# A change to a kernel

A Trainium2 kernel in raw Bass. Each change is traced through the code before it is run; then its result is given, and at the end why.

## The inputs

From the reference program:

~~~python
D_MODEL = 1024
BATCH = 1
SEQ = 256
DEPTH = 2
HEAD_DIM = 64
CONV_CH = 512
CONV_K = 3
FOX_HEADS = 8
FOX_WIDTH = FOX_HEADS * HEAD_DIM
EVEN_IN = 3 * CONV_CH + 3 * FOX_WIDTH + FOX_HEADS
Q_BLOCK = 128
NSA_GROUPS = 4
NSA_HPG = 4
NSA_HEADS = NSA_GROUPS * NSA_HPG
NSA_WIDTH = NSA_HEADS * HEAD_DIM
NSA_KV = NSA_GROUPS * HEAD_DIM
CMP_LEN = 32
CMP_STRIDE = 16
SLC_LEN = 64
SLC_TOPN = 16
WINDOW = 512
SLC_QCHUNK = 16
ODD_IN = NSA_WIDTH + 6 * NSA_KV + 3 * NSA_HEADS
REL_BUCKETS = 32
REL_MAX_DIST = 128
PEER_HEADS = 8
PEER_NKEYS = 128
PEER_EXPERTS = PEER_NKEYS * PEER_NKEYS
PEER_QDIM = 128
PEER_TOPK = 16
PEER_CHUNK = 128
N_EVEN = (DEPTH + 1) // 2
N_ODD = DEPTH // 2
EPS = 1e-6
NEG_INF = -1e30
FORCE_SCORE = 1e6
N_HEADS = D_MODEL // HEAD_DIM
SWA_Q_HEADS = N_HEADS // 2
SWA_KV_HEADS = max(1, SWA_Q_HEADS // 4)
MOBA_HEADS = N_HEADS - SWA_Q_HEADS
SWA_WIDTH = SWA_Q_HEADS * HEAD_DIM
SWA_KV_WIDTH = SWA_KV_HEADS * HEAD_DIM
MOBA_WIDTH = MOBA_HEADS * HEAD_DIM
def setup_inputs(seed=0):
    out = dict(first_inputs(seed))
    for name, value in second_inputs(seed + 1).items():
        if name != "x":
            out[name + "_2"] = value
    return out
def setup_inputs(seed=0):
    import zlib
    import numpy as np
    out = dict(_drawn_inputs(seed))
    spreads = {}
    factors = {'ada_b': 3.166,
     'even_q_g': 8.0,
     'even_k_g': 8.0,
     'odd_b_gate': 48.79,
     'odd_q_g': 8.0,
     'odd_k_g': 8.0,
     'odd_cmp_pos': 4.393,
     'ada_b_2': 2.764,
     'mix_b_in_2': 5.7,
     'attn_sinks_2': 4.736,
     'group_gain_2': 8.207,
     'rel_table': 4.234}
    for name, (base, spread) in spreads.items():
        noise = np.random.default_rng([zlib.crc32(name.encode()), seed]).standard_normal(out[name].shape)
        drawn = base * np.exp(spread * noise) if base else spread * noise
        out[name] = jnp.asarray(drawn.astype(out[name].dtype))
    for name, factor in factors.items():
        out[name] = (out[name] * factor).astype(out[name].dtype)
    return out
~~~

## The kernel

This version passes the check below. Parts that the changes do not touch are left out, as marked.

~~~python
import math
from contextlib import ExitStack
import numpy as np
import concourse.bass as bass
from concourse import mybir
F32 = mybir.dt.float32
F32R = mybir.dt.float32r
U32 = mybir.dt.uint32
ALU = mybir.AluOpType
ACT = mybir.ActivationFunctionType
AX = mybir.AxisListType
P = 128
S = 256
TT = S // P
D = 1024
KD = D // P
HD = 64
# ... lines 18 to 20 left out
FMAX = 3.0e38
# ... lines 22 to 29 left out
NCMP = 15
# ... lines 31 to 46 left out
NVEC = 30
# ... lines 48 to 74 left out
PHASES = ["mix0", "peer0", "mix1", "peer1", "ffn0", "hyb0", "ffn1", "ffn2", "hyb1", "ffn3"]
# ... lines 76 to 78 left out
def program(nc, xT, par, tab, vrow, cond, ada, stream, out):
    phases = PHASES
    start = {}
    units = 0
    for ph in phases:
# ... lines 84 to 89 left out
    split0, nsplit = {}, 0
    for ph in PHASES:
        split0[ph] = nsplit
# ... lines 93 to 95 left out
    for ph in PHASES:
# ... lines 97 to 101 left out
    for ph in PHASES[4:]:
        norm_no[ph] = k
        k += 2
    with ExitStack() as ctx:
# ... lines 106 to 111 left out
        def sem(name):
            return ctx.enter_context(nc.semaphore(name))
# ... lines 114 to 117 left out
        ps = [ctx.enter_context(nc.psum_tensor(f"ps{i}", [P, 512], F32)) for i in range(8)]
        x = sb("x", [P, KD, S])
        hT = sb("hT", [P, KD, S])
        ring = sb("ring", [P, SLOTS, UNIT])
        mods = sb("mods", [P, NVEC, KD])
        prm = sb("prm", [P, NPAR])
        stat = sb("stat", [P, 2, S])
        acol = sb("acol", [P, KD])
        small = sb("small", [P, 64])
        tok = sb("tok", [P, 48])
        arena = sb("arena", [P, NE, S])
# ... lines 129 to 141 left out
        ident, ones, bd, iota = pc("ident"), pc("ones"), pc("bd"), pc("iota")
        eps = small[:, 0:1]
        sq = cut(KD * S).rearrange("p (a b) -> p a b", a=KD)
# ... lines 145 to 238 left out
        xparts = over("norm_parts", "score", [P, 2, KD, S])
# ... lines 240 to 246 left out
        xt = x[:].rearrange("p a b -> p (a b)").rearrange("p (t d) -> p t d", t=TT)
        yt = gtmp[:].rearrange("p a b -> p (a b)").rearrange("p (t d) -> p t d", t=TT)
        hyb_yt = over("turned_outputs", "score", [P, TT, D], dt=F32)
        junk = sq.rearrange("p a b -> p (a b)").rearrange("p (q n) -> p q n", q=4)
# ... lines 251 to 253 left out
        x_sum, x_half, x_root, x_inv = tok[:, 10:14], tok[:, 14:16], tok[:, 16:18], tok[:, 18:20]
# ... lines 255 to 273 left out
        ada_read = sem("ada_read")
        x_ready = sem("x_ready")
# ... lines 276 to 278 left out
        mid_ready = sem("mid_ready")
        h_ready = sem("h_ready")
# ... lines 281 to 321 left out
        osq_ready = sem("osq_ready")
# ... lines 323 to 332 left out
        y_halved = sem("y_halved")
        y_rooted = sem("y_rooted")
        x_squared = sem("x_squared")
# ... lines 336 to 342 stand in the diff
        y_bank = sem("y_bank")
        pq_ready = sem("pq_ready")
        ps_ready = sem("ps_ready")
# ... lines 346 to 364 left out
        xlo_ready = sem("xlo_ready")
# ... lines 366 to 376 left out
        def late_phase(ph):
            return PHASES.index(ph) >= 4
# ... lines 379 to 388 left out
        def hx(kt):
            return ps[4 + kt // 2][:, kt % 2 * S:(kt % 2 + 1) * S]
# ... lines 391 to 437 left out
        def _(sp):
# ... lines 439 to 470 left out
            for tt in range(TT):
                sp.wait_ge(x_ready, KD * (len(phases) - 1) + 4 * (tt + 1))
                sp.dma_start(out[tt * P:(tt + 1) * P, :], xt[:, tt, :]).then_inc(out_done, 16)
            sp.wait_ge(out_done, 16 * TT)
        @block.tensor
        def _(pe):
            def products(out, unit, rhs, it=0, per=0, m=P, h_from=None, freed=None):
                w = slot_of(unit)
                wait_unit(pe, unit, it, per)
                for kt in range(KD):
                    if h_from is not None:
                        pe.wait_ge(h_ready, h_from + kt + 1)
# ... lines 483 to 486 left out
            def products_split(out, unit, n, xh, xl, it=0, per=0, x_from=None):
                hi, lo = (w.rearrange("p (k n) -> p k n", k=KD) for w in parts_of(unit, n))
                pe.wait_ge(wlo_ready, it * per + (n + 1))
                for kt in range(KD):
                    if x_from is not None and kt % 2 == 0:
                        pe.wait_ge(xlo_ready, x_from + kt // 2 + 1)
# ... lines 493 to 496 left out
            def products_first(banks, unit, n, x_from, h_from):
                parts = [[w.rearrange("p (k n) -> p k n", k=KD) for w in parts_of(unit + e, n + e)] for e in range(3)]
                pe.wait_ge(wlo_ready, n + 2)
                for kt in range(KD):
                    pe.wait_ge(h_ready, h_from + kt + 1)
# ... lines 502 to 511 left out
                for e, (out, (hi, lo)) in enumerate(zip(banks, parts)):
                    for kt in range(KD):
                        if e == 0:
                            pe.wait_ge(xlo_ready, x_from + kt + 1)
# ... lines 516 to 528 left out
            def busy(k, bank=ps[3]):
                for _ in range(k):
                    pe.matmul(bank[:, 0:P], ones, ones, start=True, stop=True)
            def sum_two(no, q):
                pe.wait_ge(sq_ready, 4 * no + q + 1)
                for kt in (2 * q, 2 * q + 1):
                    mm = pe.matmul(ps[0][:, 0:S], ones, sq[:, kt, :], start=(kt == 0), stop=(kt == KD - 1))
                if q == 3:
                    mm.then_inc(ss_ready, 1)
# ... lines 538 to 553 stand in the diff
                    toks = slice(tt * P, (tt + 1) * P)
                    for b in range(2):
                        cols = slice(b * 512, (b + 1) * 512)
# ... lines 557 to 563 left out
            def head_norm(c, bank=ps[3]):
                pe.wait_ge(hn_sq, c + 1)
                pe.wait_ge(hn_std, c + 1)
                pe.matmul(bank[:, 0:S], bd, hsq, start=True, stop=True).then_inc(hn_ss, 1)
            def scores(g, k, inst):
                pe.wait_ge(neg_ready, g + k + 1)
                h = slice(inst["half"] * HD, inst["half"] * HD + HD)
                bank = ps[4 + k % 2]
# ... lines 572 to 585 left out
            def turn(g, k, inst):
                bank, pr = ps[6 + k % 2], prob[:, k % 2]
# ... lines 588 to 643 left out
            def mix0(u):
# ... lines 645 to 706 left out
            def mix1(u):
# ... lines 708 to 721 left out
                def scores1(k):
                    inst, bank = mix1_insts[k], ps[4 + k % 3]
# ... lines 724 to 735 left out
                def turn1(k):
                    bank, pr = ps[4 + k % 3], prob3[k % 3]
# ... lines 738 to 861 left out
            def hyb(ph, l, u):
# ... lines 863 to 910 left out
                        for j in range(2):
                            out_row(j, (0,))
                    attend_pair(g, causal, ((o_read, r + 1),))
# ... lines 914 to 925 stand in the diff
                pe.wait_ge(wlo_ready, n + 19)
# ... lines 927 to 933 stand in the diff
                    pe.wait_ge(ffn_h, it * 4 + (NF * no + c + 1))
                    for w in range(2):
                        products_split(ps[2 * (c % 2) + w][:, 0:S], u + 2 * c + w, n + 2 * c + w,
                                       xparts[:, 0], xparts[:, 1], it, 8)
                pe.wait_ge(ffn_h, NF * no + 2)
                products_first([ps[w][:, 0:S] for w in range(3)], u, n, xlo0[ph], KD * norm_no_h[ph])
                products_split(ps[3][:, 0:S], u + 3, n + 3, xparts[:, 0], xparts[:, 1])
# ... lines 941 to 945 left out
                    pe.wait_ge(hlo_ready, NF * no + f + 1)
                    spread(u + f, n + f, f)
# ... lines 948 to 954 stand in the diff
                def query(hd):
                    products(ps[hd % 2][:, 0:S], u + hd, h, h_from=KD * norm_no_h[ph] if hd == 0 else None)
# ... lines 957 to 978 left out
                def expert_first(k):
# ... lines 980 to 987 left out
                    for kt in range(KD):
                        if kt % 2 == 0:
                            pe.wait_ge(xlo_ready, xlo0[ph] + kt // 2 + 1)
# ... lines 991 to 1032 left out
                if l:
                    for k in range(NE - 8, NE - 2):
                        if k == NE - 6:
                            pe.wait_ge(x_back, 16 * (l + 1))
                            for kt in range(KD):
                                for tt in range(TT):
                                    mm = pe.transpose(ps[2 * tt + kt // 4][:, kt % 4 * P:(kt % 4 + 1) * P],
                                                      x[:, kt, tt * P:(tt + 1) * P], ident)
                            mm.then_inc(x_turned, 1)
                        spread_t(u + k, n + k, a + k, 0, 0, False, False)
                    k = NE - 2
                    pe.wait_ge(wlo_ready, n + k + 2)
# ... lines 1045 to 1051 stand in the diff
                for b in range(2):
                    pe.wait_ge(y_act, b + 1)
                    pe.wait_ge(y_dve, b + 1)
                    for k in range(4 * b, 4 * b + 4):
                        for tt in range(TT):
                            c0 = (k % 2) * S + tt * P
                            mm = pe.transpose(ps[k // 2][:, c0:c0 + P], ysb[:, tt, k * P:(k + 1) * P], ident)
                        if k % 2:
                            mm.then_inc(y_turned, 1)
# ... lines 1061 to 1067 stand in the diff
                    busy(13, ps[4])
                if ph == "mix0":
                    pe.wait_ge(tab_ready, 1)
# ... lines 1071 to 1088 left out
        def _(act):
# ... lines 1090 to 1093 left out
            def have(func):
                act.drain()
                nc.scalar.activation(small[:, 30:31], eps, func)
            def norm_in(no, ph):
                i = phases.index(ph)
                have(ACT.Sqrt)
                for q in range(4):
                    if i:
                        act.wait_ge(x_ready, KD * (i - 1) + 2 * q + 2)
                    nc.scalar.activation(sq[:, 2 * q:2 * q + 2, :], x[:, 2 * q:2 * q + 2, :], ACT.Square).then_inc(sq_ready, 1)
                act.wait_ge(ss_ready, no + 1)
                nc.scalar.activation(stat[:, 0], ps[0][:, 0:S], ACT.Sqrt, bias=eps, scale=1.0 / D).then_inc(std_ready, 1)
                if ph.startswith("peer"):
                    have(ACT.Gelu_apprx_tanh)
            def shift(ph, vec):
# ... lines 1109 to 1133 stand in the diff
                def y_square(k):
                    if ph.startswith("hyb"):
                        act.wait_ge(y_mixed, 4 * int(ph[-1]) + k + 1)
# ... lines 1137 to 1143 left out
                    nc.scalar.activation(junk[:, k, :], y, ACT.Square, accum_out=y_sum[:, k:k + 1]).then_inc(y_squared, 1)
                def y_rooted_of(tt):
                    act.drain()
                    act.wait_ge(y_halved, TT * no + tt + 1)
                    nc.scalar.activation(y_root[:, tt:tt + 1], y_sum[:, 2 * tt + 1:2 * tt + 2], ACT.Sqrt,
                                         bias=y_half[:, tt:tt + 1], scale=1.0 / D).then_inc(y_rooted, 1)
                y_square(0)
# ... lines 1151 to 1166 stand in the diff
                    wait_used(act, unit_last - 3 + min(k, 1))
                    high(start[nxt] + k, split0[nxt] + k)
            def head_norm(c, bank, n=S, b=0, sums=ps[3]):
                nc.scalar.activation(hsq[:, 0:n], bank[:, 0:n], ACT.Square).then_inc(hn_sq, 1)
                act.wait_ge(hn_ss, c + 1)
                nc.scalar.activation(hstd[:, b, 0:n], sums[:, 0:n], ACT.Sqrt, bias=eps, scale=1.0 / HD).then_inc(hn_std, 1)
            def exps(g, k, inst):
# ... lines 1174 to 1176 left out
                for tt in range(TT):
                    cols = slice(tt * NCMP, (tt + 1) * NCMP) if n else (slice(0, P) if tt == 0 else slice(P, TW))
                    a = nc.scalar.activation(prob[:, b, cols], neg[:, b, cols], ACT.Exp, bias=negm[:, b, tt:tt + 1],
                                             scale=-1.0, accum_out=rows[:, b, tt:tt + 1])
# ... lines 1181 to 1199 left out
            def mix0(u):
# ... lines 1201 to 1209 left out
                nc.scalar.activation(ftmp[0:8, 3, :], ftmp[0:8, 2, :], ACT.Ln, bias=1.0).then_inc(logf_act, 1)
# ... lines 1211 to 1237 left out
            def mix1(u):
# ... lines 1239 to 1253 left out
                def exps1(k):
                    act.wait_ge(neg_ready, g + k + 3)
                    b = k % 3
                    for tt in range(TT):
                        cols = slice(tt * NCMP, (tt + 1) * NCMP) if mix1_insts[k]["kind"] == 0 else full_cols(tt)
                        a = nc.scalar.activation(prob3[b][:, cols], neg3[b][:, cols], ACT.Exp, bias=negm3[:, b, tt:tt + 1],
                                                 scale=-1.0, accum_out=rows3[:, b, tt:tt + 1])
# ... lines 1261 to 1268 left out
                def filled(j):
# ... lines 1270 to 1284 left out
                    elif j == 15:
                        act.wait_ge(hn_ss, hn + 9)
                        nc.scalar.activation(hstd[:, 0, 0:2 * NCMP], ps[3][:, 3 * P:3 * P + 2 * NCMP], ACT.Sqrt, bias=eps,
                                             scale=1.0 / HD).then_inc(hn_std, 1)
# ... lines 1289 to 1298 left out
                    elif j in (30, 31):
# ... lines 1300 to 1302 left out
                        nc.scalar.activation(hstd, ps[7 if p else 2][:].rearrange("p (a b) -> p a b", a=2), ACT.Sqrt, bias=eps,
                                             scale=1.0 / HD).then_inc(hn_std, 1)
# ... lines 1305 to 1313 left out
            def hyb(ph, l, u):
# ... lines 1315 to 1329 left out
                def gained(r):
                    chunk = r // 2 + 4 * (r % 2)
# ... lines 1332 to 1334 left out
                for i in range(4):
# ... lines 1336 to 1339 left out
                    nxt = b + 4 if i < 3 else b + 3
# ... lines 1341 to 1376 left out
            def ffn(ph, no, u):
# ... lines 1378 to 1406 left out
            def peer(ph, l, u):
# ... lines 1408 to 1433 left out
                def rows_hot(g, it=0, per=0):
# ... lines 1435 to 1438 left out
                    nc.scalar.activation(hot[:, g % 2, 2, :, :], hot_sq[:, g % 2, 2, :, :], ACT.Relu, bias=1.0,
                                         scale=-1.0).then_inc(hot2_ready, 1)
# ... lines 1441 to 1478 left out
                nc.scalar.activation(cond_late, cond_late, ACT.Silu).then_inc(c_ready, 1)
# ... lines 1480 to 1485 left out
                for k in range(NE - ends, NE - 2):
# ... lines 1487 to 1489 left out
                    if l and k >= NE - 6:
                        if k == NE - 6:
                            act.wait_ge(x_turned, 1)
                            have(ACT.Sqrt)
                        e = k - NE + 6
                        c = nc.scalar.copy(piece_of(xt, e), ps[e][:, :])
                        if e == 3:
                            c.then_inc(xt_ready, 1)
                if l:
# ... lines 1499 to 1512 stand in the diff
                    nc.scalar.copy(ysb[:, 0, b * 512:(b + 1) * 512], ps[4 + b][:]).then_inc(y_act, 1)
            act.wait_ge(setup_done, 1)
            act.wait_ge(c_in, 16)
# ... lines 1516 to 1528 stand in the diff
                elif ph == "mix1":
                    mix1(u)
                elif ph.startswith("peer"):
                    peer(ph, int(ph[-1]), u)
                elif ph.startswith("ffn"):
                    ffn(ph, int(ph[-1]), u)
# ... lines 1535 to 1540 left out
        def _(dve):
            V = nc.vector
            def low(unit, n, it=0, per=0):
                hi, lo = parts_of(unit, n)
                dve.wait_ge(whi_ready, it * per + (n + 1))
                V.tensor_tensor(out=lo, in0=raw_of(unit), in1=hi, op=ALU.subtract).then_inc(wlo_ready, 1)
            def norm_low(ph, xl, xh, freed=None):
                for q in range(4):
# ... lines 1549 to 1553 left out
                    V.tensor_tensor(out=xl[:, 2 * q:2 * q + 2, :], in0=hT[:, 2 * q:2 * q + 2, :],
                                    in1=xh[:, 2 * q:2 * q + 2, :], op=ALU.subtract).then_inc(xlo_ready, 1)
            def norm_in(ph, vec, gain):
# ... lines 1557 to 1561 left out
                for kt in range(KD):
                    V.scalar_tensor_tensor(out=hT[:, kt, :], in0=x[:, kt, :], scalar=acol[:, kt:kt + 1], in1=stat[:, 1],
                                           op0=ALU.mult, op1=ALU.mult).then_inc(mid_ready, 1)
            def gain_of(ph):
                vec = vec_of(ph)
                V.scalar_tensor_tensor(out=acol[:], in0=mods[:, vec + 1, :], scalar=1.0,
                                       in1=pc("pre", KD * ((norm_no[ph] - 4) // 2), KD), op0=ALU.add, op1=ALU.mult)
            def gate_columns(ph):
                hybrid = ph.startswith("hyb")
                V.scalar_tensor_tensor(out=gate_cols[:, int(hybrid)], in0=mods[:, vec_of(ph) + 2, :], scalar=1.0 if hybrid else 0.5,
                                       in1=pc("post", KD * ((norm_no[ph] - 4) // 2), KD), op0=ALU.mult,
                                       op1=ALU.mult).then_inc(gate_made, 1)
# ... lines 1574 to 1597 stand in the diff
                else:
                    wait_used(dve, start[ph] + phase_units(ph) - 1)
            def add_gated(ph):
                nxt = next_ffn(ph)
                for k in range(2):
                    low(start[nxt] + k, split0[nxt] + k)
# ... lines 1604 to 1606 left out
                def gated(k):
                    y_arrived(ph, k)
                    V.tensor_tensor(out=piece_of(yt, k), in0=ps[Y_BANK[k // 2][k % 2]][:, :],
                                    in1=row[:, k % 2 * 512:(k % 2 + 1) * 512], op=ALU.mult)
# ... lines 1611 to 1626 stand in the diff
                more = ph != phases[-1]
                row = row_of(ph)
                nxt = next_ffn(ph)
                gated = hyb_yt if hybrid else yt
                for k in range(2 if nxt else 0):
                    low(start[nxt] + k, split0[nxt] + k)
                dve.wait_ge(*row_arrived(ph))
                def mix(k):
# ... lines 1635 to 1637 left out
                    V.scalar_tensor_tensor(out=piece_of(yt, k), in0=ps[HYB_OUT[1][k // 2][k % 2]][:, :],
                                           scalar=o_inv[:, 2 + k // 2:3 + k // 2], in1=piece_of(yt, k),
                                           op0=ALU.mult, op1=ALU.add).then_inc(y_mixed, 1)
# ... lines 1641 to 1653 left out
                def add(k):
                    V.scalar_tensor_tensor(out=piece_of(xt, k), in0=piece_of(gated, k), scalar=y_inv[:, k // 2:k // 2 + 1],
                                           in1=piece_of(xt, k), op0=ALU.mult, op1=ALU.add).then_inc(x_ready, 2)
                if hybrid:
                    mix(0)
                    dve.drain()
                    gate(0)
                    mix(1)
# ... lines 1662 to 1668 stand in the diff
                    mix(3)
                    y_halved_of(1)
                    add(1)
                    gate(2)
                    dve.drain()
                    gate(3)
# ... lines 1675 to 1682 stand in the diff
                    y_halved_of(1)
# ... lines 1684 to 1698 stand in the diff
                return ps[bank + n // 2][:, (n % 2) * S:(n % 2 + 1) * S]
            def add_plain(ph, vec):
                turned = ph.startswith("peer")
# ... lines 1702 to 1705 left out
                for n in range(KD):
                    if turned:
                        dve.wait_ge(y_turned, 4 * int(ph[-1]) + n // 2 + 1)
                    V.scalar_tensor_tensor(out=x[:, n, :], in0=y_of(n, 0 if turned else 4), scalar=mods[:, vec + 2, n:n + 1], in1=x[:, n, :],
                                           op0=ALU.mult, op1=ALU.add).then_inc(x_ready, 1)
                dve.drain()
            def head_norm(c, out, bank, gcol, n=S, b=0):
# ... lines 1713 to 1716 left out
                V.scalar_tensor_tensor(out=out, in0=bank[:, 0:n], scalar=gcol, in1=hrec[:, 0:n],
                                       op0=ALU.mult, op1=ALU.mult).then_inc(hn_out, 1)
            def lowest(g, k, inst):
                wait_alone(dve, s_ready, g + k + 1)
                b = k % 2
                bank = ps[4 + b]
                first = inst.get("sink", FMAX)
                for tt in range(TT):
                    if inst["kind"] == "cmp":
                        cols = slice(tt * NCMP, (tt + 1) * NCMP)
                        o = (1 - tt) * P + CMP_LEN - 1
                        bias = nb[:, inst["nb"], inst["half"], o:o + 16 * (NCMP - 1) + 1:16]
                    else:
                        cols = slice(0, P) if tt == 0 else slice(P, TW)
                        if inst.get("row"):
                            bias = pc("cmask")[:, cols]
                        else:
                            bias = nb[:, inst["nb"], inst["half"], P:2 * P] if tt == 0 else nb[:, inst["nb"], inst["half"], 0:S]
# ... lines 1735 to 1754 left out
            def take_outputs(pairs, chunk, bank=2):
                dve.wait_ge(o_done, pairs)
                V.tensor_copy(oT[0:HD, chunk, :], ps[bank][0:HD, 0:S])
                V.tensor_copy(oT[HD:P, chunk, :], ps[bank + 1][HD:P, 0:S]).then_inc(o_read, 1)
            def ada_unit(c, k, n, cond_row):
# ... lines 1760 to 1766 left out
                V.tensor_tensor_reduce(out=w, in0=w, in1=cond_row, scale=1.0, scalar=0.0, op0=ALU.mult, op1=ALU.add,
                                       accum_out=vsum[:, c, k:k + 1]).then_inc(ada_used, 1)
            def ada_take(v, c):
                dve.drain()
                V.tensor_tensor(out=mods[:, v, :], in0=vsum[:, c, :],
                                in1=pc("adab").rearrange("p (v k) -> p v k", v=NVEC)[:, v, :], op=ALU.add).then_inc(ada_read, 1)
# ... lines 1773 to 1777 left out
            def mix0(u):
# ... lines 1779 to 1849 left out
            def mix1(u, vec):
# ... lines 1851 to 1867 left out
                def lowest1(k):
                    inst, bank, b = mix1_insts[k], ps[4 + k % 3], k % 3
# ... lines 1870 to 1876 left out
                    for tt in range(TT):
                        if inst["kind"] == 0:
                            cols, bias = slice(tt * NCMP, (tt + 1) * NCMP), nb_cmp[:, c, f, tt, :]
                        else:
                            cols, tile = full_cols(tt), nb4[c % 4]
                            bias = tile[:, f, P:2 * P] if tt == 0 else tile[:, f, 0:S]
# ... lines 1883 to 1906 left out
                V.tensor_scalar(g3[:, 0, :, 0], g3[:, 0, :, 0], pc("rowmask"), None, ALU.mult).then_inc(gate_ready, 1)
# ... lines 1908 to 1926 left out
                for n in range(KD):
                    add_piece(24 + n, ps[n]).then_inc(x_ready, 1)
                dve.drain()
            def hyb(ph, l, u):
                bcol = prm[:, COL["mixb"][0] + 13 * l:COL["mixb"][0] + 13 * l + 13]
                def project(out, bank, col, scale):
                    V.tensor_scalar(out, bank[:, 0:S], col, scale, ALU.add, ALU.mult).then_inc(q_ready, 1)
# ... lines 1934 to 1950 left out
                def gained_low(r):
                    chunk = r // 2 + 4 * (r % 2)
                    dve.wait_ge(og_ready, KD * l + r + 1)
                    V.scalar_tensor_tensor(out=og[:, 1, chunk, :], in0=oT[:, chunk, :], scalar=prm[:, g0 + chunk:g0 + chunk + 1],
                                           in1=og[:, 0, chunk, :], op0=ALU.mult, op1=ALU.subtract).then_inc(og_low, 1)
                for i in range(4):
# ... lines 1957 to 1971 left out
                    wait_used(dve, b + 1)
                    project(ks[:, 0], ps[0], b5[:, i, :], 1.0)
# ... lines 1974 to 1985 stand in the diff
                    take_outputs(r + 1, i + 4)
                gained_low(6)
                gained_low(7)
                u, n = u + 14, n + 11
                low(u + 3, n + 3)
                low(u + 4, n + 4)
                dve.wait_ge(og_std, l + 1)
                V.reciprocal(o_inv, o_root).then_inc(og_inv, 1)
# ... lines 1994 to 1996 left out
            def ffn(ph, no, u):
                n = split0[ph]
                m = ADA_FFN + 32 * no
                for f in range(NF):
# ... lines 2001 to 2012 left out
                    V.tensor_tensor(out=hid[:, e, :], in0=ps[2 * e + 1][:, 0:S], in1=sl[:, e, :],
                                    op=ALU.mult).then_inc(ffn_h, 1)
                    low(g + 4, k + 4)
                    dve.wait_ge(hhi_ready, NF * no + f + 1)
                    V.tensor_tensor(out=hparts[:, 1, f, :], in0=hid[:, e, :], in1=hparts[:, 0, f, :],
                                    op=ALU.subtract).then_inc(hlo_ready, 1)
# ... lines 2019 to 2031 left out
            def peer(ph, l, u):
# ... lines 2033 to 2049 left out
                def gates(tt):
# ... lines 2051 to 2056 left out
                    V.tensor_tensor(out=e3, in0=e3, in1=r_rec.unsqueeze(2).to_broadcast([P, PH, TOPK]),
                                    op=ALU.mult).then_inc(route_ready, 1)
# ... lines 2059 to 2186 left out
                def activations_low(j, k, it=0, per=0):
                    dve.wait_ge(ahi_ready, it * per + (k + 1))
                    V.tensor_tensor(out=alo[:, k % 2, :], in0=arena[:, j, :], in1=ahi[:, k % 2, :],
                                    op=ALU.subtract).then_inc(alo_ready, 1)
# ... lines 2191 to 2242 left out
            V.tensor_scalar(tabs[0:32, h0:h0 + 512], tabs[0:32, h0:h0 + 512], -1.0, None, ALU.mult).then_inc(tab_ready, 1)
            for k in range(KD):
                ada_unit(1, k, KD + k, cond_early)
                if k == 3:
                    dve.wait_ge(std_ready, 1)
                    V.reciprocal(stat[:, 1], stat[:, 0])
            ada_take(1, 1)
            dve.drain()
            for ph in phases:
# ... lines 2252 to 2258 stand in the diff
                    mix0(u)
                elif ph == "mix1":
                    mix1(u, vec)
                elif ph.startswith("peer"):
                    peer(ph, int(ph[-1]), u)
                elif ph.startswith("ffn"):
# ... lines 2265 to 2274 left out
        def _(pool):
            G = nc.gpsimd
            def low(unit, n):
                hi, lo = parts_of(unit, n)
                pool.wait_ge(whi_ready, n + 1)
                G.tensor_tensor(out=lo, in0=raw_of(unit), in1=hi, op=ALU.subtract).then_inc(wlo_ready, 1)
            def bias(e, f, head):
                pool.dma_start(nb[:, e, f, :], bias_tiles[head]).then_inc(bias_in[e], 16)
            def mix0():
# ... lines 2284 to 2291 left out
            def mix1():
                g = att0["mix1"]
                pool.wait_ge(x_ready, KD * phases.index("mix1"))
# ... lines 2295 to 2306 left out
                def blocks(a):
                    pool.wait_ge(kv_raw, 2 * a + 2)
                    for c in range(2):
                        src = kcv[:, 2 * a + c, :]
                        toks = bass.AP(src.tensor, src.offset, [list(src.ap[0]), [1, CMP_LEN], [16, NCMP]])
                        G.tensor_tensor(out=blk[:, a, :, c, :], in0=toks,
                                        in1=pc("pos", a * CMP_LEN, CMP_LEN).unsqueeze(2).to_broadcast([P, CMP_LEN, NCMP]),
                                        op=ALU.add).then_inc(blk_ready, 1)
# ... lines 2315 to 2321 left out
                    load(c)
                    keep(c)
            def hyb(ph, l):
# ... lines 2325 to 2335 stand in the diff
            def row_in(ph):
                pool.dma_start(row_of(ph), gate_home[row_no(ph):row_no(ph) + 1, :].to_broadcast([P, D])).then_inc(row_arrived(ph)[0], 16)
            def peer(ph, l):
                pool.wait_ge(x_ready, KD * phases.index(ph))
# ... lines 2340 to 2342 left out
                G.memset(arena[:, DIRECT:NE - 8, :], 1.0).then_inc(ones_ready, 1)
                wait_used(pool, start[ph] + PH + DIRECT - 1)
                G.memset(arena[:, NE - 8:NE, :], 1.0).then_inc(ones_ready, 1)
# ... lines 2346 to 2359 left out
                pool.dma_start(cond_late, cond[0:1, l * D:(l + 1) * D].to_broadcast([P, D])).then_inc(c_late_in, 16)
# ... lines 2361 to 2371 left out
            def ffn(ph, no):
                if no == 0:
                    pool.wait_ge(x_ready, KD * phases.index(ph))
                    pool.dma_start(cond_ffn, cond[0:1, D:2 * D].to_broadcast([P, D])).then_inc(c_late_in, 16)
# ... lines 2376 to 2412 left out
def vec_of(ph):
    return 3 * PHASES.index(ph)
norm_no_h = {ph: i for i, ph in enumerate(PHASES)}
# ... lines 2416 to 2437 left out
def weight_stream(a):
# ... lines 2439 to 2457 left out
    def ffn(l, n):
# ... lines 2459 to 2548 left out
~~~

## The check

Each version is built for the chip and then run in the instruction-level simulator with its race detector on. The run must end, and the outputs must be finite and agree with the reference within bounds. A version can fail by a data race, a semaphore race, a deadlock, NaN or inf, wrong values, a read of memory that it has not written, or a refusal by the build. The simulator fills memory that was never written with NaN and refuses most reads of bytes that still belong to an earlier tile. The race detector takes semaphore waits and drains, with what follows from them, as order. Queue order serves between TensorE's matmuls and transposes, except in the row-tile case below; on another engine it does not order a compute instruction's write after an earlier compute instruction's read, whatever the distance. It also counts as data races, when nothing orders them, two engines on one PSUM bank and 32-partition quadrant, reads included; two matmuls from different row tiles of one tiling mode into one bank and quadrant; and two Pool instructions in which different Q7 cores both read or both write the same 16 partitions, the cores being counted from each operand's start partition. A wait on an engine's compute instruction covers its earlier compute instructions. Most reads of SBUF or PSUM bytes last written under another tensor's name are refused, padding included.

## Change 1, to the kernel above

~~~diff
--- before.py
+++ after.py
@@ -336,7 +336,8 @@
         x_halved = sem("x_halved")
         x_rooted = sem("x_rooted")
         x_scaled = sem("x_scaled")
-        hx_ready = sem("hx_ready")
+        row_scaled = sem("row_scaled")
+        osq_added = sem("osq_added")
         x_turned = sem("x_turned")
         xt_ready = sem("xt_ready")
         h_free = sem("h_free")
@@ -538,16 +539,20 @@
             def sum_squares(no):
                 for q in range(4):
                     sum_two(no, q)
-            def turn_x(no, bank):
+            def turn_x(ph, bank):
+                i = PHASES.index(ph)
                 for tt in range(TT):
-                    pe.wait_ge(x_scaled, TT * no + tt + 1)
                     for kt in range(KD):
-                        mm = pe.matmul(hx(kt)[:, tt * P:(tt + 1) * P], xt[:, tt, kt * P:(kt + 1) * P], stat[:, tt, 0:P],
-                                       start=True, stop=True)
-                        if tt and kt % 2:
-                            mm.then_inc(hx_ready, 1)
-                    if tt == 0:
-                        busy(3, bank)
+                        if kt % 4 == 0:
+                            pe.wait_ge(x_ready, KD * (i - 1) + (4, 6, 6, 8)[2 * tt + kt // 4])
+                        if kt == 6 and tt == 0 and i == 4:
+                            pe.wait_ge(x_ready, KD * i)
+                        pe.transpose(hx(kt)[:, tt * P:(tt + 1) * P], xt[:, tt, kt * P:(kt + 1) * P], ident)
+                busy(6, bank)
+                for tt in range(TT):
+                    pe.wait_ge(x_scaled, TT * (i - 4) + tt + 1)
+                    pe.matmul(ps[3 - tt][:, 0:P], x_inv[:, tt:tt + 1].to_broadcast([P, P]), ident,
+                              start=True, stop=True).then_inc(row_scaled, 1)
             def finish(unit, n, banks, lhs):
                 parts = [parts_of(unit + e, n + e) for e in range(2)]
                 for tt in range(TT):
@@ -914,12 +919,11 @@
                 for j in range(2):
                     out_row(j, (1,))
                 out_row(2, range(TT))
-                pe.wait_ge(osq_ready, KD * (l + 1))
+                pe.wait_ge(osq_added, 6 * (l + 1))
                 for grp in range(2):
                     for tt in range(TT):
-                        for kt in range(4):
-                            mm = pe.matmul(ps[3][:, 2 * grp + tt:2 * grp + tt + 1], sq[:, 4 * grp + kt, tt * P:(tt + 1) * P],
-                                           ones[:, 0:1], start=(kt == 0), stop=(kt == 3))
+                        mm = pe.matmul(ps[3][:, 2 * grp + tt:2 * grp + tt + 1], sq[:, 4 * grp, tt * P:(tt + 1) * P],
+                                       ones[:, 0:1], start=True, stop=True)
                 mm.then_inc(og_sum, 1)
                 for j in range(3, 6):
                     out_row(j, range(TT))
@@ -927,7 +931,7 @@
                 pe.wait_ge(og_low, KD * (l + 1))
                 finish(u + 20, n + 17, HYB_OUT[1], lambda e, part, toks: og[:, part, 6 + e, toks])
                 pe.wait_ge(first_mixed, l + 1)
-                busy(12, ps[0])
+                busy(14, ps[0])
             def ffn(ph, no, u):
                 n = split0[ph]
                 def column(c, it):
@@ -948,7 +952,8 @@
                 pe.wait_ge(hlo_ready, NF * (no + 1))
                 pe.wait_ge(wlo_ready, n + NF)
                 finish(u + NF - 2, n + NF - 2, Y_BANK, lambda e, part, toks: hparts[:, part, NF - 2 + e, toks])
-                busy(12)
+                if ph != phases[-1]:
+                    busy(12, ps[1])
             def peer(ph, l, u):
                 h = lambda kt: hT[:, kt, :]
                 keys = pc("keys", l * NE, NE)
@@ -1045,7 +1050,7 @@
                     pe.wait_ge(alo_ready, a + k + 2)
                     finish(u + k, n + k, Y_BANK, lambda e, part, toks: (alo if part else ahi)[:, e, toks])
                     pe.wait_ge(xt_ready, 1)
-                    busy(8)
+                    busy(6, ps[1])
                     return
                 for k in range(NE - 4, NE):
                     spread_t(u + k, n + k, a + k, 0, 0, False, k == NE - 1)
@@ -1061,7 +1066,7 @@
             pe.wait_ge(params_in, 48)
             for ph in phases:
                 if late_phase(ph):
-                    turn_x(PHASES.index(ph) - 4, ps[0] if phases[phases.index(ph) - 1].startswith("hyb") else ps[3])
+                    turn_x(ph, ps[0] if phases[phases.index(ph) - 1].startswith("hyb") else ps[1])
                 elif ph != "peer1":
                     sum_squares(norm_no[ph])
                 if ph != "mix0" and not late_phase(ph):
@@ -1109,25 +1114,21 @@
                 n = norm_no_h[ph]
                 for kt in range(KD):
                     act.wait_ge(mid_ready, KD * n + kt + 1)
-                    nc.scalar.activation(hT[:, kt, :], hT[:, kt, :], ACT.Identity, bias=mods[:, vec, kt:kt + 1]).then_inc(h_ready, 1)
-            def turned_in(ph):
-                no = PHASES.index(ph) - 4
-                for kt in range(KD):
-                    act.wait_ge(hx_ready, 4 * no + kt // 2 + 1)
                     out = xparts[:, 0, kt, :] if ph.startswith("ffn") else hT[:, kt, :]
-                    nc.scalar.activation(out, hx(kt), ACT.Identity, bias=mods[:, vec_of(ph), kt:kt + 1],
-                                         scale=acol[:, kt:kt + 1]).then_inc(h_ready, 1)
-                if ph.startswith("ffn"):
-                    have(ACT.Silu)
+                    nc.scalar.activation(out, hT[:, kt, :], ACT.Identity, bias=mods[:, vec, kt:kt + 1]).then_inc(h_ready, 1)
             def x_square(ph, k):
                 act.wait_ge(x_ready, KD * PHASES.index(ph) + 2 * (k + 1))
                 nc.scalar.activation(junk[:, k, :], piece_of(xt, k), ACT.Square, accum_out=x_sum[:, k:k + 1]).then_inc(x_squared, 1)
-            def x_rooted_of(ph, tt):
-                no = PHASES.index(ph) - 3
+            def x_first_half(ph):
+                act.wait_ge(x_ready, KD * PHASES.index(ph) + 4)
+                nc.scalar.activation(junk[:, 0:2, :], xt[:, 0, :].rearrange("p (q n) -> p q n", q=2), ACT.Square,
+                                     accum_out=x_sum[:, 0:1])
                 act.drain()
-                act.wait_ge(x_halved, TT * no + tt + 1)
-                nc.scalar.activation(x_root[:, tt:tt + 1], x_sum[:, 2 * tt + 1:2 * tt + 2], ACT.Sqrt,
-                                     bias=x_half[:, tt:tt + 1], scale=1.0 / D).then_inc(x_rooted, 1)
+                nc.scalar.activation(x_root[:, 0:1], x_sum[:, 0:1], ACT.Sqrt, bias=eps, scale=1.0 / D).then_inc(x_rooted, 1)
+            def x_second_half(ph):
+                act.drain()
+                act.wait_ge(x_halved, PHASES.index(ph) - 2)
+                nc.scalar.activation(x_root[:, 1:2], x_sum[:, 3:4], ACT.Sqrt, bias=x_half[:, 1:2], scale=1.0 / D).then_inc(x_rooted, 1)
             def norm_out(ph, unit_last):
                 no = PHASES.index(ph) - 4
                 more = ph != phases[-1]
@@ -1151,16 +1152,13 @@
                 y_square(1)
                 y_rooted_of(0)
                 y_square(2)
-                if more:
-                    x_square(ph, 0)
                 y_square(3)
                 y_rooted_of(1)
                 if more:
-                    x_square(ph, 1)
-                    x_rooted_of(ph, 0)
+                    x_first_half(ph)
                     x_square(ph, 2)
                     x_square(ph, 3)
-                    x_rooted_of(ph, 1)
+                    x_second_half(ph)
             def next_high(ph, unit_last):
                 nxt = next_ffn(ph)
                 for k in range(3 if nxt else 0):
@@ -1499,14 +1497,12 @@
                     nxt = next_ffn(ph)
                     for k in range(2):
                         high(start[nxt] + k, split0[nxt] + k)
-                    x_square(ph, 0)
-                    x_square(ph, 1)
-                    x_rooted_of(ph, 0)
+                    x_first_half(ph)
                     x_square(ph, 2)
                     wait_used(act, u + NE - 2)
                     high(start[nxt] + 2, split0[nxt] + 2)
                     x_square(ph, 3)
-                    x_rooted_of(ph, 1)
+                    x_second_half(ph)
                     return
                 wait_used(act, u + NE - 1)
                 for b in range(2):
@@ -1516,13 +1512,13 @@
             nc.scalar.activation(cond_early, cond_early, ACT.Silu).then_inc(c_ready, 1)
             act.wait_ge(params_in, 48)
             for ph in phases:
-                if late_phase(ph):
-                    turned_in(ph)
-                else:
+                if not late_phase(ph):
                     norm_in(norm_no[ph], ph)
-                    if ph == "mix0":
-                        act.wait_ge(ada_read, 2)
-                    shift(ph, vec_of(ph))
+                if ph == "mix0":
+                    act.wait_ge(ada_read, 2)
+                shift(ph, vec_of(ph))
+                if ph.startswith("ffn"):
+                    have(ACT.Silu)
                 u = start[ph]
                 if ph == "mix0":
                     mix0(u)
@@ -1574,24 +1570,26 @@
             def halved(out, sums, semaphore, count, signal):
                 dve.wait_ge(semaphore, count)
                 V.tensor_scalar(out, sums, 1.0 / D, EPS, ALU.mult, ALU.add).then_inc(signal, 1)
-            def x_halved_of(ph, tt):
+            def x_halved_of(ph):
                 no = PHASES.index(ph) - 3
-                halved(x_half[:, tt:tt + 1], x_sum[:, 2 * tt:2 * tt + 1], x_squared, 4 * no + 2 * tt + 1, x_halved)
+                halved(x_half[:, 1:2], x_sum[:, 2:3], x_squared, 2 * no + 1, x_halved)
             def x_scaled_of(ph, tt):
                 no = PHASES.index(ph) - 3
                 dve.wait_ge(x_rooted, TT * no + tt + 1)
-                V.reciprocal(x_inv[:, tt:tt + 1], x_root[:, tt:tt + 1])
-                dve.drain()
-                V.tensor_scalar(stat[:, tt, 0:P], ident, x_inv[:, tt:tt + 1], None, ALU.mult).then_inc(x_scaled, 1)
+                V.reciprocal(x_inv[:, tt:tt + 1], x_root[:, tt:tt + 1]).then_inc(x_scaled, 1)
             def turned_in(ph):
                 vec = vec_of(ph)
-                for q in range(4):
-                    dve.wait_ge(h_ready, KD * norm_no_h[ph] + 2 * q + 2)
-                    for kt in (2 * q, 2 * q + 1):
-                        V.tensor_scalar(hT[:, kt, :], hx(kt), acol[:, kt:kt + 1], mods[:, vec, kt:kt + 1], ALU.mult, ALU.add)
-                    dve.drain()
-                    V.tensor_tensor(out=xparts[:, 1, 2 * q:2 * q + 2, :], in0=hT[:, 2 * q:2 * q + 2, :],
-                                    in1=xparts[:, 0, 2 * q:2 * q + 2, :], op=ALU.subtract).then_inc(xlo_ready, 2)
+                for tt in range(TT):
+                    dve.wait_ge(row_scaled, TT * (PHASES.index(ph) - 4) + tt + 1)
+                    V.tensor_copy(stat[:, 0, tt * P:(tt + 1) * P], ps[3 - tt][:, 0:P])
+                dve.drain()
+                for kt in range(KD):
+                    V.scalar_tensor_tensor(out=hT[:, kt, :], in0=hx(kt), scalar=acol[:, kt:kt + 1], in1=stat[:, 0, :],
+                                           op0=ALU.mult, op1=ALU.mult).then_inc(mid_ready, 1)
+                for kt in range(KD if ph.startswith("ffn") else 0):
+                    dve.wait_ge(h_ready, KD * norm_no_h[ph] + kt + 1)
+                    V.scalar_tensor_tensor(out=xparts[:, 1, kt, :], in0=hT[:, kt, :], scalar=mods[:, vec, kt:kt + 1],
+                                           in1=xparts[:, 0, kt, :], op0=ALU.add, op1=ALU.subtract).then_inc(xlo_ready, 1)
             def y_arrived(ph, k):
                 if k < 3:
                     dve.wait_ge(y_bank, 3 * row_no(ph) + k + 1)
@@ -1611,16 +1609,13 @@
                     dve.drain()
                 def add(k):
                     V.tensor_tensor(out=piece_of(xt, k), in0=piece_of(xt, k), in1=piece_of(yt, k), op=ALU.add).then_inc(x_ready, 2)
-                for k in range(3):
+                for k in range(4):
                     gated(k)
                     add(k)
-                x_halved_of(ph, 0)
-                gated(3)
                 x_scaled_of(ph, 0)
-                add(3)
-                x_halved_of(ph, 1)
+                x_halved_of(ph)
+                low(start[nxt] + 2, split0[nxt] + 2)
                 x_scaled_of(ph, 1)
-                low(start[nxt] + 2, split0[nxt] + 2)
             def add_normed(ph):
                 no = PHASES.index(ph) - 4
                 hybrid = ph.startswith("hyb")
@@ -1662,7 +1657,6 @@
                     y_halved_of(0)
                     dve.drain()
                     gate(1)
-                    low(start[nxt] + 2, split0[nxt] + 2)
                     mix(2)
                     y_scale(0)
                     add(0)
@@ -1675,8 +1669,6 @@
                 else:
                     y_halved_of(0)
                     gate(0)
-                    if nxt:
-                        low(start[nxt] + 2, split0[nxt] + 2)
                     gate(1)
                     y_scale(0)
                     add(0)
@@ -1684,15 +1676,14 @@
                     add(1)
                     gate(2)
                     gate(3)
-                if more:
-                    x_halved_of(ph, 0)
                 y_scale(1)
                 add(2)
+                add(3)
                 if more:
                     x_scaled_of(ph, 0)
-                add(3)
-                if more:
-                    x_halved_of(ph, 1)
+                    x_halved_of(ph)
+                    if nxt:
+                        low(start[nxt] + 2, split0[nxt] + 2)
                     x_scaled_of(ph, 1)
                 dve.drain()
             def y_of(n, bank=4):
@@ -1974,12 +1965,15 @@
                     if i < 3:
                         wait_used(dve, b + 2)
                         project(qs[:, 0], ps[1], b3[:, i + 1, :], -SCALE)
+                    if i == 3:
+                        low(b + 3, m + 3)
                     take_outputs(r, i)
                     dve.wait_ge(bias_in[1], i * 32 + 32 * (bias0[ph] + 1))
                     g = g + 2
                     for k in range(2):
                         lowest(g, k, causal[k])
-                    low(b + 4 if i < 3 else b + 3, m + 3)
+                    if i < 3:
+                        low(b + 4, m + 3)
                     for k in range(2):
                         normalize(g, k, causal[k])
                     low(b + 5 if i < 3 else b + 4, m + 4)
@@ -2252,7 +2246,7 @@
                 vec = vec_of(ph)
                 if not late_phase(ph):
                     norm_in(ph, vec, pc("norm", KD * norm_no[ph], KD))
-                elif ph.startswith("ffn"):
+                else:
                     turned_in(ph)
                 u = start[ph]
                 if ph == "mix0":
@@ -2325,11 +2319,20 @@
                 pool.wait_ge(x_ready, KD * phases.index(ph))
                 if l == 0:
                     pool.dma_start(vr[0:1, :, :, :], vrow).then_inc(vr_in, 16)
+                def add_squares(r):
+                    pool.wait_ge(osq_ready, KD * l + r + 1)
+                    first, chunk = 4 * (r % 2), r // 2 + 4 * (r % 2)
+                    pool.drain()
+                    G.tensor_tensor(out=sq[:, first, :], in0=sq[:, first, :], in1=sq[:, chunk, :], op=ALU.add).then_inc(osq_added, 1)
                 for i in range(4):
                     for e in range(2):
                         pool.wait_ge(o_read, i * 2 + (e + pair0[ph] - 1))
                         for f in range(2):
                             bias(e, f, i + (16 + 4 * f) if e == 0 else i * 2 + (24 + f))
+                    for r in (2 * i - 2, 2 * i - 1) if i >= 2 else ():
+                        add_squares(r)
+                add_squares(6)
+                add_squares(7)
             def row_out(ph, col):
                 row = gate_home[row_no(ph):row_no(ph) + 1, :]
                 pool.dma_start(row.rearrange("a (k p) -> p (a k)", p=P), col, allow_slow_non_contiguous=True).then_inc(row_home, 16)
~~~

### Trace

**Step 1, the hunks in order.**
1. `hx_ready` goes; `row_scaled` and `osq_added` come in.
2. `turn_x(ph, bank)` now transposes raw `xt` into `hx` (ps4 to ps7), runs `busy(6, bank)`, then broadcasts `x_inv` into ps3 and ps2.
3. The hybrid sum of squares waits on `osq_added` and uses one matmul per column of ps3.
4. Busy counts and banks change: ps[0] in `hyb`, ps[1] in `ffn` and `peer`.
5. ACT: `shift` writes `xparts[:, 0]` for ffn phases; ACT `turned_in` goes; `x_first_half` and `x_second_half` replace `x_rooted_of`.
6. `norm_out`, the peer tail and the ACT phase loop follow.
7. DVE: `x_halved_of` is for tile 1 only, `x_scaled_of` is a reciprocal only, and `turned_in` is rewritten for all late phases.
8. `add_gated`, `add_normed` and the `low` calls are reordered, one of them also in `hyb` at i=3.
9. Pool sums squares in `add_squares`.

**Step 2, transposes against readers of ps4 to ps7.** `add(k)` raises `x_ready` by 2. For i=4 the base is 8·3=24. The waits are 28 (tt 0, kt 0), 30 (tt 0, kt 4), 32 (kt 6, the i==4 line), then 30 and 32 for tt 1. `xt` pieces 0 and 1 are complete at 28, piece 2 at 30 and piece 3 at 32, so the reads of `xt` are covered.

Are the outputs still in those banks? `Y_BANK` is left out. In peer1 the x transposes use ps0 to ps3 while the sums are open, so the outputs lie in ps4 to ps7. If they lie in order, pieces 0 and 1 are read before 28 and piece 2 before 30. Piece 3 (ps7) is read by `gated(3)`, which comes after `add(2)`; `if kt == 6 and tt == 0 and i == 4` waits for it.

**Step 3, the same after `add_normed`.** In an ffn phase `gate(0)` and `gate(1)` precede `add(1)`. ACT's squares 0 and 1 precede `y_rooted_of(0)`, which `y_scale(0)` needs. So ps4 and ps5 are free at +4. `gate(3)` precedes `add(2)`, and `y_scale(1)` needs `y_rooted_of(1)`, behind `y_square(3)`. So ps6 and ps7 are free at +6. In a hybrid phase `mix(3)` stands before `add(1)`, so every mix has read its bank at +4. Engines are held apart by bank, as the Trainium skill's PSUM page asks.

**Step 4, ps3, ps2 and the busy banks.** Before the broadcasts PE has passed `x_ready` +8. In ffn, `hlo_ready` at NF*(no+1) shows the DVE products done, and they need ACT's `sl`. So ps1 is free for `busy(12, ps[1])`. In peer1 `xt_ready` follows ACT's fourth copy, so ps0 to ps3 are free. After hyb, ps[0] is used behind `first_mixed`, as it was. DVE reads ps3 after `row_scaled` +1 while PE may write ps2, another bank. Can the next phase overwrite ps2 or ps3 too early? `products_first` waits on `h_ready`, which needs `mid_ready`, which follows DVE's copies and drain. The opening of `hyb` is left out, but `query`-style products carry `h_from`.

**Step 5, the broadcast's value.** With lhsT[k,m]=x_inv[k] and rhs the identity, out[m,n]=x_inv[n], the token factor along the free axis. The destination `[:, 0:P]` and the copy to `stat[:, 0, tt*P:(tt+1)*P]` agree in shape. The stationary operand is SBUF with step 0 over 128 columns; its partitions come from dim 0. The product x·acol·inv plus shift equals the old value. `x_inv` is overwritten next phase only after DVE waited on `row_scaled`, so PE's read is over.

**Step 6, counters.** `mid_ready`: four early phases give 32, and ffn0 waits 33 to 40. `x_squared`: two per phase, DVE waits 2·no+1 (1, 3, ...). `x_halved`: one per phase, ACT waits index−2 (1 for peer1). `x_rooted` and `x_scaled` keep two per phase. `row_scaled` in ffn0: 1, 2. `xlo_ready` still totals 8 per ffn phase, and `products_first` waits kt+1, met exactly. One engine raises each in these phases.

**Step 7, DVE `turned_in`.** The copies to `stat` are drained before use. `hT` is written, ACT reads it after `mid_ready`, and DVE rereads it after `h_ready`, which implies its own writes completed. The low part is `(hT + mods) - xparts[:, 0]`, the right residue. For hybrids ACT updates `hT` in place and `turned_in` makes no low part. Does old `hT` still have readers? PE's peer1 matmuls precede its `row_scaled` increments. `acol`: `gain_of`'s call is not printed; if made in the preceding add, the drain covers it.

**Step 8, ACT squares.** `x_first_half` reads [P,2,512] and writes `junk[:, 0:2]` of equal shape; the accumulator adds over the free elements, giving the 1024-sum. A drain precedes the Sqrt, with bias `eps` and scale 1/D. The second half reads `x_sum[:, 3:4]` after a drain, with `x_half[:, 1:2]` = sum/D+EPS. The two factors are right.

**Step 9, Pool squares.** r=2: `first`=0, chunk 1. r=3: 4 and 5. r=4: 0 and 2. r=7: 4 and 7. Calls: r=2,3 at i=2; r=4,5 at i=3; then 6,7. That is six, matching `6 * (l + 1)`. Slices 0 and 4 hold r=0 and 1, covered by `osq_ready` of 3 and above. `pool.drain()` orders each in-place sum after the last. All partitions keep their core. PE then reads slices 0 and 4 only, and `og_sum` carries the order on.

Can Pool block a bias load? At i=2 it has issued both loads before waiting for squares 2 and 3, whose outputs belong to i=1. The i=3 loads come after. ACT's exact place for `gained(3)` is left out; DVE finishes only 6 and 7 after its loop, which agrees with squares being made in time.

**Step 10, moved `low` calls.** Peer1: `low(+2)` needs ACT's `high(+2)`, which needs `wait_used(u + NE - 2)`; PE reaches that use without any new DVE result. `x_halved_of` comes before `low`, so `x_second_half` can follow. In `add_normed` the `low` is only later, and PE cannot need it before `x_scaled` 2.

In `hyb` at i=3, `low(b + 3, m + 3)` now precedes `take_outputs` and both `lowest` calls. If ACT's `high` of that unit followed the second pair's exponentials, the engines would lock. ACT computes `nxt` at the head of its loop body, which suggests `high` comes early; the deciding lines are left out, so no fault is shown.

**Step 11, weighing.** No printed line gives a race or a wrong value. The riskiest new access is the early transpose into ps7 while piece 3 is still unread; the i==4 wait closes it in peer1, and `gate(3)` before `add(2)` closes it in an ffn phase. The remaining risk is a hang from hidden ACT order in `hyb`. The forecast is a pass.

Verdict before the run: it passes the check (chance of passing: 77 in 100).

### Result

The version passed the check. It also gave the right result on a Trainium2 chip.

## Why change 1 passed

A near version failed with a data race:

~~~text
RaceCondition: Single-core race (core 0)
READ(arena) without proper synchronization with prior op WRITE(arena) which is Pool instruction #602, but this READ is only synchronized with Pool instructions through #499.
Prior Instruction I-19044 :  PL TensorTensor wait:S[osq_ready]>=3 out=[dt.float32@arena_set:[[32768, 128], [1, 256]]] in=[dt.float32@arena_set:[[32768, 128], [1, 256]], dt.float32@arena_set+256:[[32768, 128], [1, 256]]] op=AluOpType.add  update:S[osq_added]++1
[cut]
~~~

From that version to this one:

~~~diff
--- before.py
+++ after.py
@@ -2323,4 +2323,5 @@
                     pool.wait_ge(osq_ready, KD * l + r + 1)
                     first, chunk = 4 * (r % 2), r // 2 + 4 * (r % 2)
+                    pool.drain()
                     G.tensor_tensor(out=sq[:, first, :], in0=sq[:, first, :], in1=sq[:, chunk, :], op=ALU.add).then_inc(osq_added, 1)
                 for i in range(4):
~~~

The riskiest new access is Pool's in-place sum. `add_squares` writes `sq[:, 0, :]` for r = 2, and then r = 4 and r = 6 read that slice back; r = 3, 5 and 7 do the same on slice 4. The wait on `osq_ready` covers only the squares that another engine made. It says nothing about Pool's own previous sum. `pool.drain()`, standing before each `G.tensor_tensor`, closes that gap.

The near version differs by that line alone. Its message gives the earlier write as a Pool add with `wait:S[osq_ready]>=3`, output at offset 0 and inputs at 0 and 256. That is r = 2 with l = 0: `first` 0, chunk 1. The read was synchronized with Pool only through #499, before the write #602. The reader is likely Pool's r = 4 sum, since the tensor engine reads only after `osq_added` reaches 6, and that covers all six sums.

The deciding rule comes from the checker and this message: waits and drains give order, while Pool queue order does not make an earlier result visible to a later read. The Trainium skill's GPSIMD page warns of stale reads where a different core wrote the partitions. Here all operands span the same 128 partitions, so that warning does not cover this case, and no chip run of the near version is shown: harm on the chip from the missing drain is not established.

The trace in hindsight. The forecast was right. Step 9 decided it: it counted the six sums against `6 * (l + 1)` and named `pool.drain()` as what orders each in-place sum, which the near run confirms. Step 11 nevertheless ranked the early transpose into ps7 as the riskiest access; the near run bears on the Pool sum instead. 

Step 2 rested on a guess at `Y_BANK`, step 4 on the unseen opening of `hyb`, step 7 on an unprinted `gain_of` call, and steps 9 and 10 on ACT's hidden order in `hyb`. The pass settles the doubt about a deadlock from `low(b + 3, m + 3)` at i = 3, and shows no race at the ps7 transpose under the checker.

To carry over. When a sum is accumulated in place over several Pool instructions, check that a drain or a wait stands between each write and the next read of the same slice. A wait on another engine's producer of the other operand does not cover it, unless that engine was itself already ordered after the earlier write.
